# A change to a kernel

A Trainium2 kernel in Tile for eight cores. Each change is traced through the code before it is run; then its result is given, and at the end why.

## The inputs

From the reference program:

~~~python
D_MODEL = 1024
BATCH = 1
SEQ = 512
DEPTH = 1
CONV_WIDTH = 1024
CONV_K = 3
MLSTM_HEADS = 8
MLSTM_DQK = 128
MLSTM_DV = 128
MLSTM_CHUNK = 64
MLSTM_QK_W = MLSTM_HEADS * MLSTM_DQK
MLSTM_V_W = MLSTM_HEADS * MLSTM_DV
RMS_EPS = 1e-6
N_BRANCHES = 2
N_EXPERTS = 64
N_GROUPS = 8
TOPK_GROUPS = 4
GROUP_SCORE_TOPK = 2
TOP_K = 8
D_EXPERT = 256
D_SHARED = 256
ROUTED_SCALE = 2.5
PLE_DIM = 256
ALPHA = (2 * DEPTH) ** 0.25
BETA = (8 * DEPTH) ** -0.25
LN_EPS = 1e-5
IN_WIDTH = 3 * CONV_WIDTH + 2 * MLSTM_QK_W + 2 * MLSTM_V_W + 2 * MLSTM_HEADS + N_BRANCHES * D_MODEL
kernel_name = 'hybrid_conv_mlstm_moe_deepnorm'
_drawn_inputs = setup_float32
def setup_float32(seed: int = 0) -> dict:
    key = jax.random.key(0)
    ks = jax.random.split(key, 32)
    def nrm(k, shape, scale):
        return jax.random.normal(k, shape, jnp.float32) * scale
    H = MLSTM_HEADS
    return {
        'x': nrm(ks[0], (BATCH, SEQ, D_MODEL), 1.0),
        'p': nrm(ks[1], (DEPTH, BATCH, SEQ, PLE_DIM), 1.0),
        'w_in': nrm(ks[2], (DEPTH, D_MODEL, IN_WIDTH), D_MODEL ** -0.5),
        'conv_w': nrm(ks[3], (DEPTH, CONV_K, CONV_WIDTH), CONV_K ** -0.5),
        'b_igate': nrm(ks[4], (DEPTH, H), 0.1),
        'b_fgate': jnp.linspace(3.0, 6.0, H, dtype=jnp.float32)[None, :] + nrm(ks[5], (DEPTH, H), 0.1),
        'mlstm_norm_g': 1.0 + nrm(ks[6], (DEPTH, MLSTM_V_W), 0.02),
        'w_branch_a': nrm(ks[7], (DEPTH, CONV_WIDTH, D_MODEL), BETA * CONV_WIDTH ** -0.5),
        'w_branch_b': nrm(ks[8], (DEPTH, MLSTM_V_W, D_MODEL), BETA * MLSTM_V_W ** -0.5),
        'w_out': nrm(ks[9], (DEPTH, D_MODEL, D_MODEL), BETA * D_MODEL ** -0.5),
        'ln1_g': 1.0 + nrm(ks[10], (DEPTH, D_MODEL), 0.02),
        'ln1_b': nrm(ks[11], (DEPTH, D_MODEL), 0.02),
        'w_router': nrm(ks[12], (DEPTH, D_MODEL, N_EXPERTS), D_MODEL ** -0.5),
        'router_bias': nrm(ks[13], (DEPTH, N_EXPERTS), 0.01),
        'w_exp_gate': nrm(ks[14], (DEPTH, N_EXPERTS, D_MODEL, D_EXPERT), D_MODEL ** -0.5),
        'w_exp_up': nrm(ks[15], (DEPTH, N_EXPERTS, D_MODEL, D_EXPERT), D_MODEL ** -0.5),
        'w_exp_down': nrm(ks[16], (DEPTH, N_EXPERTS, D_EXPERT, D_MODEL), BETA * D_EXPERT ** -0.5),
        'w_sh_gate': nrm(ks[17], (DEPTH, D_MODEL, D_SHARED), D_MODEL ** -0.5),
        'w_sh_up': nrm(ks[18], (DEPTH, D_MODEL, D_SHARED), D_MODEL ** -0.5),
        'w_sh_down': nrm(ks[19], (DEPTH, D_SHARED, D_MODEL), BETA * D_SHARED ** -0.5),
        'w_ple_gate': nrm(ks[20], (DEPTH, D_MODEL, D_MODEL), D_MODEL ** -0.5),
        'w_ple_proj': nrm(ks[21], (DEPTH, PLE_DIM, D_MODEL), BETA * PLE_DIM ** -0.5),
        'ln2_g': 1.0 + nrm(ks[22], (DEPTH, D_MODEL), 0.02),
        'ln2_b': nrm(ks[23], (DEPTH, D_MODEL), 0.02),
    }
def setup_float32(seed=0):
    import zlib
    import numpy as np
    out = dict(_drawn_inputs(seed))
    spreads = {}
    factors = {'b_igate': 64.0, 'mlstm_norm_g': 4.488, 'ln2_g': 7.997, 'ln2_b': 8.225}
    for name, (base, spread) in spreads.items():
        noise = np.random.default_rng([zlib.crc32(name.encode()), seed]).standard_normal(out[name].shape)
        drawn = base * np.exp(spread * noise) if base else spread * noise
        out[name] = __import__('jax').numpy.asarray(drawn.astype(out[name].dtype))
    for name, factor in factors.items():
        out[name] = (out[name] * factor).astype(out[name].dtype)
    return out
def setup_inputs():
    return {k: jnp.asarray(v).astype(jnp.bfloat16) for k, v in setup_float32(0).items()}
~~~

## The kernel

This version passes the check below.

~~~python
from concourse import mybir
import concourse.bass as bass
ACT = mybir.ActivationFunctionType
ALU = mybir.AluOpType
BF = mybir.dt.bfloat16
F32 = mybir.dt.float32
ALPHA = 2.0 ** 0.25
N_CORES = 8
LIMIT = 32
E_SLOTS = 6
CAP = 32
WINDOW = 2400
BEFORE_MX, AFTER_X1 = 15, 0
def input_shard_spec():
    sh = ("core_a", "core_b", "hbm")
    return {
        "conv_w": (None, None, sh),
        "b_igate": (None, sh),
        "b_fgate": (None, sh),
        "mlstm_norm_g": (None, sh),
        "w_branch_a": (None, None, sh),
        "w_branch_b": (None, None, sh),
        "w_exp_gate": (None, sh, None, None),
        "w_exp_up": (None, sh, None, None),
        "w_exp_down": (None, sh, None, None),
        "w_sh_gate": (None, None, sh),
        "w_sh_up": (None, None, sh),
        "w_sh_down": (None, sh, None),
        "w_ple_gate": (None, None, sh),
        "w_ple_proj": (None, None, sh),
    }
def kernel(tc, ins, outs):
    nc = tc.nc
    out = outs[0]
    G = [list(range(N_CORES))]
    pid = nc.sync.partition_id()
    vpid = nc.vector.partition_id()
    def sync_dep(later, earlier, why):
        tc.add_manual_dep(
            later.ins,
            earlier.ins.name,
            mybir.DependencyInfo(mybir.DependencyClass.Sync, mybir.DependencyReason.DATA),
            reason=why,
        )
    with tc.sbuf_pool(name="sb", bufs=1) as sb, tc.psum_pool(name="ps", bufs=8) as psp, tc.manual_schedule():
        def ps(shape, dt=F32, name="ps"):
            return psp.tile(shape, dt, name=name, tag="ps")
        pools = {"cur": sb}
        def P(shape, dt, name, tag=None):
            return sb.tile(shape, dt, name=name, tag=tag or name)
        mixctx = tc.sbuf_pool(name="mix", bufs=1)
        pools["cur"] = mixctx.__enter__()
        def T(shape, dt, name, tag=None, bufs=None):
            kw = {"bufs": bufs} if bufs else {}
            return pools["cur"].tile(shape, dt, name=name, tag=tag or name, **kw)
        x = ins["x"]
        xs = T([128, 4, 1024], BF, "xs", tag="b8a")
        for i in range(4):
            nc.sync.dma_start(out=xs[:, i, :], in_=x[0, 128 * i:128 * (i + 1), :])
        win = P([128, 8, 8, 128], BF, "win", tag="big16b")
        wvg = T([128, 8, 130], BF, "wvg")
        w16 = P([128, 8, 16], BF, "w16")
        Q, K, O, CI, CO, CV, M0, M1, V = range(9)
        col = {CI: 0, CO: 1024, CV: 2048, Q: 3072, K: 4096, V: 5120, O: 6144, M0: 7184, M1: 8208}
        def load_win(b):
            nc.sync.dma_start(
                out=wvg[:, :, 0:128] if b == V else win[:, b],
                in_=ins["w_in"][0, :, bass.ds(pid * 128 + col[b], 128)].rearrange("(k p) c -> p k c", p=128),
            )
        nc.sync.dma_start(out=w16[:], in_=ins["w_in"][0, :, 7168:7184].rearrange("(k p) c -> p k c", p=128))
        load_win(V)
        load_win(O)
        bg = T([128, 2], BF, "bg")
        nc.sync.dma_start(out=bg[:, 0:1], in_=ins["b_igate"][0, :].partition_broadcast(128))
        nc.sync.dma_start(out=bg[:, 1:2], in_=ins["b_fgate"][0, :].partition_broadcast(128))
        load_win(CI)
        load_win(CV)
        load_win(CO)
        cw = T([128, 3], BF, "cw")
        nc.sync.dma_start(out=cw[:], in_=ins["conv_w"][0].rearrange("j c -> c j"))
        load_win(K)
        load_win(Q)
        ngb = T([128, 128], BF, "ngb")
        nc.sync.dma_start(out=ngb[:], in_=ins["mlstm_norm_g"][0, :].partition_broadcast(128))
        load_win(M1)
        load_win(M0)
        wa = T([128, 8, 128], BF, "wa")
        nc.sync.dma_start(out=wa[:], in_=ins["w_branch_a"][0].rearrange("(p k) c -> p k c", k=8))
        wb = T([128, 8, 128], BF, "wb")
        nc.sync.dma_start(out=wb[:], in_=ins["w_branch_b"][0].rearrange("(p k) c -> p k c", k=8))
        lnp = {}
        def load_ln(nm):
            lnp[nm] = P([128, 512], BF, nm)
            for f in range(2):
                load(lnp[nm][64 * f:64 * f + 64, :], ins[nm][0, 512 * f:512 * f + 512].partition_broadcast(64))
        chain = []
        window = [WINDOW]
        def load(out, in_, ns=120):
            d = nc.sync.dma_start(out=out, in_=in_)
            total = ns
            for before, ns_before in reversed(chain):
                if total + ns_before > window[0]:
                    sync_dep(d, before, "keep few loads in flight")
                    break
                total += ns_before
            chain.append((d, ns))
        psb = T([128, 4, 256], BF, "psb")
        load(psb[:], ins["p"][0, 0].rearrange("(p t) c -> p t c", t=4), 760)
        wpp = P([128, 2, 128], BF, "wpp")
        load(wpp[:], ins["w_ple_proj"][0].rearrange("(k p) c -> p k c", p=128))
        load_ln("ln1_g")
        load_ln("ln1_b")
        wrb = P([128, 8, 64], BF, "wrb")
        load(wrb[:].rearrange("p (f c) e -> p f c e", f=2), ins["w_router"][0].rearrange("(f p c) e -> p f c e", f=2, c=4), 370)
        rbb = P([64, 64], BF, "rbb")
        load(rbb[:], ins["router_bias"][0].partition_broadcast(64))
        xres = P([128, 512], BF, "xres")
        for f in range(2):
            load(xres[64 * f:64 * f + 64, :], x[0, bass.ds(pid * 64, 64), 512 * f:512 * f + 512])
        wout = P([128, 8, 1024], BF, "wout", tag="big16")
        for q in range(8):
            load(wout[:, q], ins["w_out"][0, 128 * q:128 * q + 128], 790)
        wpg = P([128, 8, 128], BF, "wpg")
        load(wpg[:], ins["w_ple_gate"][0].rearrange("(p k) c -> p k c", k=8), 760)
        wsgu = P([128, 2, 8, 32], BF, "wsgu")
        load(wsgu[:, 0], ins["w_sh_gate"][0].rearrange("(p k) c -> p k c", k=8))
        load(wsgu[:, 1], ins["w_sh_up"][0].rearrange("(p k) c -> p k c", k=8))
        wg = P([128, 8, 8, 256], BF, "wg")
        wu = P([128, 8, 8, 256], BF, "wu")
        wd = P([128, 8, 2, 1024], BF, "wd")
        wsd = P([128, 1024], BF, "wsd")
        todo = []
        for e in range(8):
            for dst, src in ((wg, "w_exp_gate"), (wu, "w_exp_up"), (wd, "w_exp_down")):
                for h in range(2):
                    if dst is wd:
                        todo.append((wd[:, e, h], ins[src][0, e, 128 * h:128 * h + 128]))
                    else:
                        todo.append((dst[:, e, 4 * h:4 * h + 4], ins[src][0, e].rearrange("(p k) c -> p k c", k=8)[:, 4 * h:4 * h + 4]))
        def load_experts(n, behind=None):
            first = True
            while todo and n:
                d, src = todo.pop(0)
                load(d, src, 790)
                if behind is not None and first:
                    sync_dep(chain[-1][0], behind, "leave the queue to the exchange")
                first = False
                n -= 1
        load_experts(BEFORE_MX)
        ident = P([128, 128], BF, "ident")
        identf = P([128, 128], F32, "identf")
        alphaI = P([128, 2, 128], BF, "alphaI")
        trii = P([128, 128], F32, "trii")
        tris = P([128, 128], BF, "tris")
        onesf = P([128, 128], F32, "onesf")
        pair = P([128, 128], F32, "pair")
        iota = P([128, CAP], F32, "iota")
        half_m = P([128, 1], F32, "half_m")
        warm_in = P([128, 512], BF, "warm_in")
        ones_b = P([128, 1], BF, "ones_b")
        nc.vector.memset(ones_b[:], 1.0)
        eps = P([1, 2], F32, "eps")
        nc.vector.memset(eps[:, 0:1], 0.0)
        nc.vector.memset(eps[:, 1:2], 1e-5)
        negbig = T([1, 512], F32, "negbig", tag="f0")
        nc.vector.memset(warm_in[:], 0.0)
        nc.gpsimd.memset(half_m[:], -0.5)
        nc.gpsimd.memset(onesf[:], 1.0)
        nc.scalar.preload_act_table_set("natural_log_exp_and_others")
        nc.gpsimd.affine_select(out=ident[:], in_=onesf[:], pattern=[[1, 128]], compare_op=ALU.is_equal, fill=0.0, base=0, channel_multiplier=-1)
        nc.gpsimd.affine_select(out=identf[:], in_=onesf[:], pattern=[[1, 128]], compare_op=ALU.is_equal, fill=0.0, base=0, channel_multiplier=-1)
        nc.gpsimd.affine_select(out=trii[:], in_=onesf[:], pattern=[[1, 128]], compare_op=ALU.is_ge, fill=0.0, base=0, channel_multiplier=-1)
        nc.gpsimd.affine_select(out=tris[:], in_=onesf[:], pattern=[[1, 128]], compare_op=ALU.is_gt, fill=0.0, base=0, channel_multiplier=-1)
        nc.gpsimd.iota(iota[:], pattern=[[1, CAP]], base=1, channel_multiplier=0, allow_small_or_imprecise_dtypes=True)
        nc.gpsimd.memset(negbig[:], -3.0e38)
        nc.vector.tensor_tensor(out=pair[:, 0:64], in0=identf[:, 0:64], in1=identf[:, 64:128], op=ALU.add)
        nc.vector.tensor_scalar(out=pair[:, 64:128], in0=pair[:, 0:64], scalar1=0.5, scalar2=None, op0=ALU.mult)
        nc.vector.tensor_scalar(out=pair[:, 0:64], in0=pair[:, 0:64], scalar1=0.5, scalar2=None, op0=ALU.mult)
        nc.vector.tensor_scalar(out=alphaI[:, 0, :], in0=identf[:], scalar1=ALPHA, scalar2=None, op0=ALU.mult)
        nc.vector.scalar_tensor_tensor(out=alphaI[:, 1, :], in0=identf[:], scalar=ALPHA, in1=alphaI[:, 0, :], op0=ALU.mult, op1=ALU.subtract)
        def warm(n, cols=512):
            p = ps([128, 512], name="warm")
            for _ in range(n):
                nc.tensor.matmul(out=p[:, 0:cols], lhsT=ident[:], rhs=warm_in[:, 0:cols], start=True, stop=True)
        warm(5)
        def bcast(dst, src, stream=0, **kw):
            with tc.collective(replica_groups=G, shared_outs=[dst], sems=1, stream=stream) as cc:
                inc = cc.remote_dma_broadcast_einops(dst, src, remote_sem=cc.sems[0], **kw)
                cc.wait_inc(cc.sems[0], inc, acquire=[dst])
        xT = T([128, 8, 512], BF, "xT", tag="b8b")
        bgf = T([128, 2], F32, "bgf")
        va = T([128, 4, 129], BF, "va")
        u = T([128, 514], BF, "u")
        nc.gpsimd.memset(va[:, :, 128:129], 1.0)
        nc.gpsimd.memset(u[:, 0:2], 0.0)
        for i in range(4):
            pt = ps([128, 8, 128], BF)
            for k in range(8):
                nc.tensor.transpose(out=pt[:, k, :], in_=xs[:, i, 128 * k:128 * k + 128], identity=ident[:])
            nc.vector.tensor_copy(xT[:, 0:5, 128 * i:128 * i + 128], pt[:, 0:5])
            nc.scalar.copy(xT[:, 5:8, 128 * i:128 * i + 128], pt[:, 5:8])
            if i == 3:
                nc.vector.tensor_copy(
                    wvg[:, :, 128:130].unsqueeze(3),
                    w16[:].rearrange("p k (g h) -> p k g h", g=2)[:, :, :, bass.ds(vpid, 1)],
                )
        pv = [ps([128, 2, 130], name="pv") for _ in range(2)]
        nc.vector.tensor_copy(bgf[:], bg[:])
        for i in range(4):
            for k in range(8):
                nc.tensor.matmul(out=pv[i // 2][:, i % 2, :], lhsT=xT[:, k, 128 * i:128 * i + 128], rhs=wvg[:, k, :], start=(k == 0), stop=(k == 7))
        gz = T([128, 2, 4], F32, "gz")
        for g in (1, 0):
            for i in range(2):
                nc.vector.tensor_scalar(out=gz[:, g, 2 * i:2 * i + 2], in0=pv[i][:, :, 128 + g], scalar1=bgf[:, g:g + 1], scalar2=None, op0=ALU.add)
        ea = T([128, 4], F32, "ea")
        logf = T([128, 4], F32, "logf")
        nc.vector.scalar_tensor_tensor(out=ea[:], in0=gz[:, 1, :], scalar=-1.0, in1=gz[:, 1, :], op0=ALU.mult, op1=ALU.max)
        nc.scalar.activation(ea[:], ea[:], ACT.Exp, scale=-1.0)
        nc.scalar.activation(ea[:], ea[:], ACT.Ln, bias=1.0)
        nc.scalar.preload_act_table_set("exp_and_others")
        nc.vector.scalar_tensor_tensor(out=logf[:], in0=gz[:, 1, :], scalar=0.0, in1=ea[:], op0=ALU.min, op1=ALU.subtract)
        for i in range(2):
            nc.vector.tensor_copy(va[:, 2 * i:2 * i + 2, 0:128], pv[i][:, :, 0:128])
        ogt = T([128, 4, 128], F32, "ogt", tag="ogt")
        po = ps([128, 4, 128])
        def zo(i):
            for k in range(8):
                nc.tensor.matmul(out=po[:, i, :], lhsT=xT[:, k, 128 * i:128 * i + 128], rhs=win[:, O, k, :], start=(k == 0), stop=(k == 7))
        zo(0)
        zo(1)
        pF = ps([128, 4])
        nc.tensor.matmul(out=pF[:], lhsT=trii[:], rhs=logf[:], start=True, stop=False)
        for d in range(1, 4):
            nc.tensor.matmul(out=pF[:, d:4], lhsT=onesf[:], rhs=logf[:, 0:4 - d], start=False, stop=(d == 3))
        Fc = T([128, 4], F32, "Fc")
        nc.vector.tensor_copy(Fc[:], pF[:])
        av = T([128, 4], F32, "av")
        nc.vector.tensor_tensor(out=av[:], in0=gz[:, 0, :], in1=Fc[:], op=ALU.subtract)
        zo(2)
        paT = ps([1, 512])
        for i in range(4):
            nc.tensor.transpose(out=paT[:, 128 * i:128 * i + 128], in_=av[:, i:i + 1], identity=identf[:])
        Mr = T([1, 512], F32, "Mr", tag="f1")
        nc.vector.tensor_tensor_scan(out=Mr[:], data0=paT[:], data1=negbig[:], initial=-3.0e38, op0=ALU.max, op1=ALU.max)
        zo(3)
        nc.scalar.copy(ogt[:], po[:])
        def zT(b):
            p = ps([128, 512])
            for k in range(8):
                nc.tensor.matmul(out=p[:], lhsT=win[:, b, k, :], rhs=xT[:, k, :], start=(k == 0), stop=(k == 7))
            return p
        cit = T([128, 512], BF, "cit", tag="cit")
        nc.scalar.copy(cit[:], zT(CI)[:])
        pM = ps([128, 512])
        nc.tensor.matmul(out=pM[:], lhsT=onesf[0:1, :], rhs=Mr[:], start=True, stop=True)
        D = []
        for i in range(4):
            Di = T([128, 512 - 128 * i], BF, f"D{i}")
            nc.scalar.activation(Di[:], pM[:, 128 * i:512], ACT.Exp, scale=-1.0, bias=av[:, i:i + 1])
            nc.gpsimd.affine_select(out=Di[:, 0:128], in_=Di[:, 0:128], pattern=[[1, 128]], compare_op=ALU.is_ge, fill=0.0, base=0, channel_multiplier=-1)
            D.append(Di)
        cwf = T([128, 3], F32, "cwf")
        nc.gpsimd.tensor_copy(cwf[:], cw[:])
        nc.vector.tensor_tensor(out=u[:, 2:514], in0=zT(CV)[:], in1=cit[:], op=ALU.mult)
        cvt = T([128, 512], F32, "cvt")
        nc.vector.tensor_scalar(out=cvt[:], in0=u[:, 0:512], scalar1=cwf[:, 0:1], scalar2=None, op0=ALU.mult)
        nc.vector.scalar_tensor_tensor(out=cvt[:], in0=u[:, 1:513], scalar=cwf[:, 1:2], in1=cvt[:], op0=ALU.mult, op1=ALU.add)
        nc.vector.scalar_tensor_tensor(out=cvt[:], in0=u[:, 2:514], scalar=cwf[:, 2:3], in1=cvt[:], op0=ALU.mult, op1=ALU.add)
        kT = T([128, 512], BF, "kT")
        nc.vector.tensor_copy(kT[:], zT(K)[:])
        qT = T([128, 512], BF, "qT")
        nc.scalar.mul(qT[:], zT(Q)[:], 128.0 ** -0.5)
        nc.scalar.activation(ogt[:], ogt[:], ACT.Tanh, scale=0.5)
        wrf = P([128, 8, 64], F32, "wrf")
        nc.gpsimd.tensor_copy(wrf[:], wrb[:])
        rbf = P([64, 64], F32, "rbf")
        nc.gpsimd.tensor_copy(rbf[:], rbb[:])
        ng2 = T([128, 128], F32, "ng2")
        nc.gpsimd.tensor_scalar(out=ng2[:], in0=ngb[:], scalar1=0.5, scalar2=None, op0=ALU.mult)
        pco = ps([128, 512])
        def part(p, b, ks):
            for k in ks:
                nc.tensor.matmul(out=p[:], lhsT=win[:, b, k, :], rhs=xT[:, k, :], start=(k == 0), stop=(k == 7))
        part(pco, CO, range(0, 4))
        W = []
        for i in range(4):
            pS = ps([128, 512 - 128 * i])
            nc.tensor.matmul(out=pS[:], lhsT=kT[:, 128 * i:128 * i + 128], rhs=qT[:, 128 * i:512], start=True, stop=True)
            Wi = T([128, 512 - 128 * i], BF, f"W{i}")
            nc.vector.tensor_tensor(out=Wi[:], in0=pS[:], in1=D[i][:], op=ALU.mult)
            W.append(Wi)
        pMt = ps([128, 4])
        for i in range(4):
            nc.tensor.matmul(out=pMt[:, i:i + 1], lhsT=Mr[:, 128 * i:128 * i + 128], rhs=onesf[0:1, 0:1], start=True, stop=True)
        enm = T([128, 4], F32, "enm")
        nc.vector.tensor_tensor(out=enm[:], in0=pMt[:], in1=Fc[:], op=ALU.add)
        nc.scalar.activation(enm[:], enm[:], ACT.Exp, scale=-1.0)
        part(pco, CO, range(4, 8))
        nc.gpsimd.tensor_scalar(out=ogt[:], in0=ogt[:], scalar1=1.0, scalar2=None, op0=ALU.add)
        nc.gpsimd.tensor_tensor(out=ogt[:], in0=ogt[:], in1=ng2[:].unsqueeze(1).to_broadcast([128, 4, 128]), op=ALU.mult)
        pnd = [ps([128, 2, 129]), ps([128, 2, 129])]
        for j in range(4):
            for i in range(j + 1):
                nc.tensor.matmul(out=pnd[j // 2][:, j % 2, :], lhsT=W[i][:, 128 * (j - i):128 * (j - i) + 128], rhs=va[:, i, :], start=(i == 0), stop=(i == j))
        yaT = T([128, 512], BF, "yaT")
        nc.vector.tensor_tensor(out=yaT[:], in0=pco[:], in1=cvt[:], op=ALU.mult)
        yaA = T([128, 8, 512], BF, "yaA", tag="b8a")
        ybT = T([128, 512], BF, "ybT", tag="cit")
        gt0 = T([128, 512], BF, "gt0")
        gt1 = T([128, 512], BF, "gt1")
        ybA = wd[:, 6:8].rearrange("p e f c -> p (e f c)").rearrange("p (k t) -> p k t", k=8)
        bcast(yaA[:], yaT[:], repeat="R (p k) f -> S (R p) k f", sizes={"k": 8})
        pm1 = ps([128, 512])
        part(pm1, M1, range(8))
        ssq = T([128, 4], F32, "ssq")
        junk = T([128, 128], F32, "junk")
        den = T([128, 4], F32, "den")
        t2 = T([128, 4], F32, "t2")
        for h in range(2):
            nc.scalar.activation(den[:, 2 * h:2 * h + 2], pnd[h][:, :, 128], ACT.Abs)
        for j in range(4):
            nc.scalar.activation(junk[:], pnd[j // 2][:, j % 2, 0:128], ACT.Square, scale=128.0 ** -0.5, accum_out=ssq[:, j:j + 1])
        nc.vector.tensor_tensor(out=den[:], in0=den[:], in1=enm[:], op=ALU.max)
        nc.vector.scalar_tensor_tensor(out=t2[:], in0=den[:], scalar=1e-6, in1=den[:], op0=ALU.mult, op1=ALU.mult)
        nc.vector.tensor_tensor(out=t2[:], in0=t2[:], in1=ssq[:], op=ALU.add)
        cxb = tc.collective(replica_groups=G, shared_outs=[ybA], sems=1, stream=1)
        ccb = cxb.__enter__()
        sc = T([128, 4], F32, "sc")
        nc.gpsimd.tensor_tensor(out=sc[:], in0=t2[:], in1=half_m[:].to_broadcast([128, 4]), op=ALU.pow)
        nc.scalar.activation(gt1[:], pm1[:], ACT.Tanh, scale=0.5)
        pm0 = ps([128, 512])
        part(pm0, M0, range(0, 5))
        yb = T([128, 4, 128], BF, "yb")
        pyT = ps([128, 4, 128], BF)
        for h in range(2):
            nc.vector.tensor_tensor(out=ogt[:, 2 * h:2 * h + 2, :], in0=pnd[h][:, :, 0:128], in1=ogt[:, 2 * h:2 * h + 2, :], op=ALU.mult)
        for j in range(4):
            nc.vector.tensor_scalar(out=yb[:, j, :], in0=ogt[:, j, :], scalar1=sc[:, j:j + 1], scalar2=None, op0=ALU.mult)
            nc.tensor.transpose(out=pyT[:, j, :], in_=yb[:, j, :], identity=ident[:])
        nc.vector.tensor_copy(ybT[:].rearrange("p (j c) -> p j c", j=4), pyT[:])
        part(pm0, M0, range(5, 8))
        nc.scalar.activation(gt0[:], pm0[:], ACT.Tanh, scale=0.5)
        nc.scalar.preload_act_table_set("silu_and_others")
        pA = ps([128, 512])
        for k in range(8):
            nc.tensor.matmul(out=pA[:], lhsT=wa[:, k, :], rhs=yaA[:, k, :], start=(k == 0), stop=(k == 7))
        pT = T([128, 2, 4, 128], BF, "pT")
        ppt = ps([128, 2, 4, 128], BF)
        for kk in range(2):
            for t in range(4):
                nc.tensor.transpose(out=ppt[:, kk, t, :], in_=psb[:, t, 128 * kk:128 * kk + 128], identity=ident[:])
        nc.scalar.copy(pT[:], ppt[:])
        inc = ccb.remote_dma_broadcast_einops(ybA, ybT[:], remote_sem=ccb.sems[0], repeat="R (p k) f -> S (R p) k f", sizes={"k": 8})
        ccb.wait_inc(ccb.sems[0], inc, acquire=[ybA])
        cxb.__exit__(None, None, None)
        for g in (gt0, gt1):
            nc.gpsimd.tensor_scalar(out=g[:], in0=g[:], scalar1=0.5, scalar2=0.5, op0=ALU.mult, op1=ALU.add)
        mxa = T([128, 512], F32, "mxa", tag="f0")
        nc.vector.tensor_tensor(out=mxa[:], in0=gt0[:], in1=pA[:], op=ALU.mult)
        pgb = ps([128, 2, 4, 128], BF)
        for n, nm in enumerate(("ln1_g", "ln1_b")):
            for c in range(4):
                nc.tensor.transpose(out=pgb[:, n, c, :], in_=lnp[nm][:].rearrange("q (p c) -> q c p", c=4)[:, c, :], identity=ident[:])
        gbT = T([128, 2, 4, 2, 64], F32, "gbT", tag="gbT")
        nc.scalar.copy(gbT[:].rearrange("p n c f q -> p (n c f q)"), pgb[:].rearrange("p n c q -> p (n c q)"))
        wrg = P([128, 8, 64], F32, "wrg")
        for f in range(2):
            nc.vector.tensor_tensor(
                out=wrg[:, 4 * f:4 * f + 4, :], in0=wrf[:, 4 * f:4 * f + 4, :],
                in1=gbT[:, 0, :, f, :], op=ALU.mult)
        ph = [ps([128, 256]), ps([128, 256])]
        for h in range(2):
            for f in range(2):
                for n in range(2):
                    nc.tensor.matmul(out=ph[h][64 * f:64 * f + 64, :], lhsT=alphaI[:, n, 64 * f:64 * f + 64], rhs=xres[:, 256 * h:256 * h + 256], start=(n == 0), stop=False)
        warm(4)
        mxb = T([128, 512], F32, "mxb", tag="f1")
        mx = T([128, 512], BF, "mx", tag="kT")
        pB = [ps([128, 256]), ps([128, 256])]
        for h in range(2):
            for k in range(8):
                nc.tensor.matmul(out=pB[h][:], lhsT=wb[:, k, :], rhs=ybA[:, k, 256 * h:256 * h + 256], start=(k == 0), stop=(k == 7))
        for h in range(2):
            hs = slice(256 * h, 256 * h + 256)
            nc.vector.tensor_tensor(out=mxb[:, hs], in0=gt1[:, hs], in1=pB[h][:], op=ALU.mult)
            nc.vector.tensor_tensor(out=mx[:, hs], in0=mxa[:, hs], in1=mxb[:, hs], op=ALU.add)
        mxA = T([128, 8, 64], BF, "mxA")
        bcast(mxA[:], mx[:], rearrange="R q (S a) -> S q R a")
        ppj = ps([128, 4, 128])
        for t in range(4):
            for kk in range(2):
                nc.tensor.matmul(out=ppj[:, t, :], lhsT=pT[:, kk, t, :], rhs=wpp[:, kk, :], start=(kk == 0), stop=(kk == 1))
        ppr = P([128, 4, 128], F32, "ppr")
        nc.scalar.mul(ppr[:], ppj[:], 0.5)
        psum_gb = ps([64, 2, 64])
        for n in range(2):
            for f in range(2):
                for c in range(4):
                    nc.tensor.matmul(out=psum_gb[:, n, :], lhsT=gbT[:, n, c, f, :], rhs=wrf[:, 4 * f + c, :], start=(f == 0 and c == 0), stop=(f == 1 and c == 3))
        gbw = P([64, 2, 64], F32, "gbw")
        nc.vector.tensor_scalar(out=gbw[:, 0, :], in0=psum_gb[:, 0, :], scalar1=-1.0, scalar2=None, op0=ALU.mult)
        nc.vector.tensor_copy(gbw[:, 1, :], psum_gb[:, 1, :])
        for h in range(2):
            for k in range(8):
                for f in range(2):
                    lo = 512 * f + 256 * h
                    nc.tensor.matmul(out=ph[h][64 * f:64 * f + 64, :], lhsT=mxA[:, k, :], rhs=wout[:, k, lo:lo + 256], start=False, stop=(k == 7))
        mixctx.__exit__(None, None, None)
        moectx = tc.sbuf_pool(name="moe", bufs=1, reuse_waits="tile")
        pools["cur"] = moectx.__enter__()
        def layer_norm(pin, g, b, tagp, pieces):
            pmm = ps([128, 2], name="pmm")
            nc.tensor.matmul(out=pmm[:], lhsT=onesf[0:1, :], rhs=eps[:], start=True, stop=False)
            st = T([128, len(pieces), 6], F32, tagp + "st")
            for n in range(len(pieces)):
                nc.vector.bn_stats(out=st[:, n, :], in_=pin[n])
            mv = T([128, 2], F32, tagp + "mv")
            nc.vector.bn_aggr(out=mv[:], in_=st[:])
            nc.vector.scalar_tensor_tensor(out=mv[:, 1:2], in0=mv[:, 0:1], scalar=mv[:, 0:1], in1=mv[:, 1:2], op0=ALU.mult, op1=ALU.add)
            nc.tensor.matmul(out=pmm[:], lhsT=pair[:], rhs=mv[:], start=False, stop=True)
            mm = T([128, 2], F32, tagp + "mm")
            nc.vector.tensor_copy(mm[:], pmm[:])
            va_ = T([128, 1], F32, tagp + "va")
            nc.vector.scalar_tensor_tensor(out=va_[:], in0=mm[:, 0:1], scalar=mm[:, 0:1], in1=mm[:, 1:2], op0=ALU.mult, op1=ALU.subtract, reverse1=True)
            rs = T([128, 1], F32, tagp + "rs")
            nc.gpsimd.tensor_tensor(out=rs[:], in0=va_[:], in1=half_m[:], op=ALU.pow)
            c = T([128, 512], F32, tagp + "c")
            for n, (c0, w) in enumerate(pieces):
                hs = slice(c0, c0 + w)
                nc.vector.scalar_tensor_tensor(out=c[:, hs], in0=pin[n], scalar=mm[:, 0:1], in1=g[:, hs], op0=ALU.subtract, op1=ALU.mult)
            return mm, rs, c
        r1 = T([128, 512], F32, "r1")
        pxt = ps([128, 4, 128])
        xrT = T([128, 4, 128], F32, "xrT")
        for h in range(2):
            nc.scalar.copy(r1[:, 256 * h:256 * h + 256], ph[h][:])
        for c in range(4):
            nc.tensor.transpose(out=pxt[:, c, :], in_=r1[:].rearrange("q (p c) -> q c p", c=4)[:, c, :], identity=identf[:])
        nc.scalar.copy(xrT[:], pxt[:])
        mm1, rs1, c1 = layer_norm([ph[0][:], ph[1][:]], lnp["ln1_g"], lnp["ln1_b"], "n1", ((0, 256), (256, 256)))
        plg = ps([64, 64])
        for c in range(4):
            for f in range(2):
                nc.tensor.matmul(out=plg[:], lhsT=xrT[:, c, 64 * f:64 * f + 64], rhs=wrg[:, 4 * f + c, :], start=(c == 0 and f == 0), stop=(c == 3 and f == 1))
        x1 = T([128, 512], F32, "x1")
        x1b = T([128, 512], BF, "x1b")
        x1A = T([128, 4, 1024], BF, "x1A", tag="d8")
        gA = P([128, 4, 8], BF, "gA")
        cx = tc.collective(replica_groups=G, shared_outs=[x1A[:], gA[:]], sems=2)
        cc = cx.__enter__()
        inc = 0
        for h in range(2):
            hs = slice(256 * h, 256 * h + 256)
            nc.vector.scalar_tensor_tensor(out=x1b[:, hs], in0=c1[:, hs], scalar=rs1[:], in1=lnp["ln1_b"][:, hs], op0=ALU.mult, op1=ALU.add)
            for f in range(2):
                lo = 512 * f + 256 * h
                inc += cc.remote_dma_broadcast_einops(
                    x1A[:, :, lo:lo + 256], x1b[64 * f:64 * f + 64, hs], remote_sem=cc.sems[0],
                    repeat="R (p t) f -> S (R p) t f", sizes={"t": 4})
        cc.wait_inc(cc.sems[0], inc, acquire=[x1A[:]])
        load_experts(AFTER_X1, cc.last_trigger)
        lg = T([64, 64], F32, "lg")
        nc.vector.scalar_tensor_tensor(out=lg[:], in0=gbw[:, 0, :], scalar=mm1[0:64, 0:1], in1=plg[:], op0=ALU.mult, op1=ALU.add)
        nc.vector.scalar_tensor_tensor(out=lg[:], in0=lg[:], scalar=rs1[0:64, :], in1=gbw[:, 1, :], op0=ALU.mult, op1=ALU.add)
        sco = T([64, 64], F32, "sco")
        nc.scalar.activation(sco[:], lg[:], ACT.Tanh, scale=0.5)
        nc.vector.tensor_scalar(out=sco[:], in0=sco[:], scalar1=0.5, scalar2=0.5, op0=ALU.mult, op1=ALU.add)
        sel = T([64, 64], F32, "sel")
        nc.vector.tensor_tensor(out=sel[:], in0=sco[:], in1=rbf[:], op=ALU.add)
        srt = T([64, 8, 8], F32, "srt")
        for g in range(8):
            nc.vector.max(out=srt[:, g, :], in_=sel[:, 8 * g:8 * g + 8])
        gsc = T([64, 8], F32, "gsc")
        nc.vector.tensor_tensor(out=gsc[:], in0=srt[:, :, 0], in1=srt[:, :, 1], op=ALU.add)
        gso = T([64, 8], F32, "gso")
        nc.vector.max(out=gso[:], in_=gsc[:])
        gpen = T([64, 8], F32, "gpen")
        nc.vector.tensor_scalar(out=gpen[:], in0=gsc[:], scalar1=gso[:, 3:4], scalar2=-1.0e30, op0=ALU.is_lt, op1=ALU.mult)
        selm = T([64, 8, 8], F32, "selm")
        nc.vector.tensor_tensor(out=selm[:], in0=sel[:].rearrange("p (g e) -> p g e", g=8), in1=gpen[:].unsqueeze(2).to_broadcast([64, 8, 8]), op=ALU.add)
        top = T([64, 8], F32, "top")
        nc.vector.max(out=top[:], in_=selm[:].rearrange("p g e -> p (g e)"))
        wsel = T([64, 64], F32, "wsel")
        nc.vector.scalar_tensor_tensor(out=wsel[:], in0=selm[:].rearrange("p g e -> p (g e)"), scalar=top[:, 7:8], in1=sco[:], op0=ALU.is_ge, op1=ALU.mult)
        wsum = T([64, 1], F32, "wsum")
        nc.vector.reduce_sum(out=wsum[:], in_=wsel[:], axis=mybir.AxisListType.X)
        wrec = T([64, 1], F32, "wrec")
        nc.vector.reciprocal(wrec[:], wsum[:])
        gat = T([64, 64], BF, "gat")
        nc.vector.tensor_scalar(out=gat[:], in0=wsel[:], scalar1=wrec[:], scalar2=2.5, op0=ALU.mult, op1=ALU.mult)
        inc = cc.remote_dma_broadcast_einops(gA[:], gat[:], remote_sem=cc.sems[1], rearrange="R (p t) (S e) -> S (R p) t e", sizes={"t": 4})
        cc.wait_inc(cc.sems[1], inc, acquire=[gA[:]])
        window[0] = 4000
        load_experts(6, cc.last_trigger)
        for t in range(4):
            load(wsd[32 * t:32 * t + 32, :], ins["w_sh_down"][0])
        load_ln("ln2_g")
        load_ln("ln2_b")
        load_experts(48)
        cx.__exit__(None, None, None)
        warm(16)
        x1T = T([128, 8, 4, 128], BF, "x1T", tag="c8")
        for t in range(4):
            pt = ps([128, 8, 128], BF)
            for k in range(8):
                nc.tensor.transpose(out=pt[:, k, :], in_=x1A[:, t, :].rearrange("p (d k) -> p k d", k=8)[:, k, :], identity=ident[:])
            nc.vector.tensor_copy(x1T[:, 0:5, t, :], pt[:, 0:5])
            nc.scalar.copy(x1T[:, 5:8, t, :], pt[:, 5:8])
        ppg = ps([128, 4, 128])
        def ple_gate(ts):
            for t in ts:
                for k in range(8):
                    nc.tensor.matmul(out=ppg[:, t, :], lhsT=x1T[:, k, t, :], rhs=wpg[:, k, :], start=(k == 0), stop=(k == 7))
        ple_gate((0,))
        msk = T([128, 4, 8], BF, "msk")
        nc.vector.tensor_scalar(out=msk[:], in0=gA[:], scalar1=0.0, scalar2=None, op0=ALU.is_gt)
        ppos = ps([128, 64])
        nc.tensor.matmul(out=ppos[:, 0:32], lhsT=tris[:], rhs=msk[:].rearrange("p t e -> p (t e)"), start=True, stop=True)
        nc.tensor.matmul(out=ppos[0:1, 32:64], lhsT=ones_b[:], rhs=msk[:].rearrange("p t e -> p (t e)"), start=True, stop=True)
        ple_gate((1, 2))
        GT = T([128, 9, 128], BF, "GT")
        pos = T([128, 32], F32, "pos")
        nc.vector.scalar_tensor_tensor(out=pos[:], in0=ppos[:, 0:32], scalar=1.0, in1=msk[:].rearrange("p t e -> p (t e)"), op0=ALU.add, op1=ALU.mult)
        count = T([1, 32], F32, "count")
        nc.scalar.copy(count[:], ppos[0:1, 32:64])
        S = T([128, 32, CAP], BF, "S")
        SW = T([128, 32, CAP], BF, "SW")
        for t in range(4):
            sl = slice(8 * t, 8 * t + 8)
            nc.vector.tensor_tensor(
                out=S[:, sl, :], in0=iota[:].unsqueeze(1).to_broadcast([128, 8, CAP]),
                in1=pos[:, sl].unsqueeze(2).to_broadcast([128, 8, CAP]), op=ALU.is_equal)
            nc.gpsimd.tensor_tensor(
                out=SW[:, sl, :], in0=S[:, sl, :],
                in1=gA[:, t, :].unsqueeze(2).to_broadcast([128, 8, CAP]), op=ALU.mult)
        xe = P([128, 8, 4, 256], BF, "xe", tag="big16")
        n_ev = 0
        for tp in range(2):
            for k in range(8):
                pg = ps([128, 2, 256])
                for tt in range(2):
                    t = 2 * tp + tt
                    nc.tensor.matmul(out=pg[:, tt, :], lhsT=x1A[:, t, :].rearrange("p (d k) -> p k d", k=8)[:, k, :], rhs=S[:, 8 * t:8 * t + 8, :].rearrange("p e c -> p (e c)"), start=True, stop=True)
                eng = nc.vector.tensor_copy if n_ev % 2 == 1 and n_ev != 15 else nc.scalar.copy
                n_ev += 1
                eng(xe[:, k, 2 * tp:2 * tp + 2, :], pg[:])
        ple_gate((3,))
        plt = T([128, 4, 128], F32, "plt")
        nc.scalar.activation(plt[:], ppg[:], ACT.Tanh, scale=0.5)
        psh = ps([128, 2, 128])
        for gu in range(2):
            for k in range(8):
                for t in range(4):
                    nc.tensor.matmul(out=psh[32 * t:32 * t + 32, gu, :], lhsT=wsgu[:, gu, k, :], rhs=x1T[:, k, t, :], start=(k == 0), stop=(k == 7))
        shs = T([128, 128], F32, "shs")
        nc.scalar.activation(shs[:], psh[:, 0, :], ACT.Silu)
        nc.vector.tensor_tensor(out=GT[:, 8, :], in0=shs[:], in1=psh[:, 1, :], op=ALU.mult)
        nc.vector.scalar_tensor_tensor(out=x1[:], in0=c1[:], scalar=rs1[:], in1=lnp["ln1_b"][:], op0=ALU.mult, op1=ALU.add)
        ple = T([128, 4, 128], BF, "ple")
        nc.vector.scalar_tensor_tensor(out=ple[:], in0=plt[:], scalar=1.0, in1=ppr[:], op0=ALU.add, op1=ALU.mult)
        pleA = T([64, 8, 128], BF, "pleA")
        bcast(pleA[:], ple[:], rearrange="R (S p) t c -> S (p t) R c", sizes={"t": 4})
        oe = P([128, 8, 1024], BF, "oe", tag="big16b")
        r2 = T([128, 512], F32, "r2")
        def gate_up(e):
            pgu = ps([128, 2, 2, 4, CAP])
            for gu, w in ((0, wg), (1, wu)):
                for f in range(2):
                    for k in range(8):
                        nc.tensor.matmul(out=pgu[:, gu, f], lhsT=w[:, e, k, 128 * f:128 * f + 128], rhs=xe[:, k, :, CAP * e:CAP * e + CAP], start=(k == 0), stop=(k == 7))
            sg = T([128, 2, 128], BF, "sg", bufs=2)
            nc.scalar.activation(sg[:], pgu[:, 0].rearrange("p f t c -> p f (t c)"), ACT.Silu)
            hT = T([128, 2, 128], BF, "hT", bufs=2)
            nc.vector.tensor_tensor(out=hT[:], in0=sg[:], in1=pgu[:, 1].rearrange("p f t c -> p f (t c)"), op=ALU.mult)
            return hT
        def down(e, hT):
            for hf in range(2):
                pd = ps([128, 512])
                for f in range(2):
                    nc.tensor.matmul(out=pd[:], lhsT=hT[:, f, :], rhs=wd[:, e, f, 512 * hf:512 * hf + 512], start=(f == 0), stop=(f == 1))
                eng = nc.vector.tensor_copy if hf == 0 else nc.scalar.copy
                eng(oe[:, e, 512 * hf:512 * hf + 512], pd[:])
        def crowded():
            yy = P([128, 4, 1024], F32, "yy", tag="big16")
            gres = T([128, 4, 8], F32, "gres")
            g2 = T([128, 4, 8], F32, "g2")
            diag = T([128, 8, 128], BF, "diag", tag="xrT")
            sgx = T([128, 512], BF, "sgx", tag="x1b")
            hx = T([128, 4, 2, 128], BF, "hx", tag="r1")
            done = E_SLOTS
            with tc.If(most > LIMIT):
                nc.vector.scalar_tensor_tensor(out=gres[:], in0=pos[:].rearrange("p (t e) -> p t e", t=4), scalar=CAP + 0.5, in1=gA[:], op0=ALU.is_gt, op1=ALU.mult)
                for t in range(4):
                    for j in range(4):
                        nc.sync.dma_start(out=g2[32 * t:32 * t + 32, j, :], in_=gres[32 * j:32 * j + 32, t, :])
                nc.vector.memset(diag[:], 0.0)
                with tc.For_i(0, 4) as j:
                    for t in range(4):
                        ts = slice(32 * t, 32 * t + 32)
                        nc.vector.tensor_copy(diag[ts, 0:done, ts], GT[ts, 0:done, bass.ds(32 * j, 32)])
                    with tc.For_i(0, 2) as hf:
                        pc = ps([128, 512])
                        for e in range(done):
                            nc.tensor.matmul(out=pc[:], lhsT=diag[:, e, :], rhs=oe[:, e, bass.ds(512 * hf, 512)], start=(e == 0), stop=(e == done - 1))
                        nc.vector.tensor_copy(yy[:, bass.ds(j, 1), bass.ds(512 * hf, 512)].squeeze(1), pc[:])
                with tc.For_i(0, 8) as e:
                    ne = nc.values_load(fulli[:, bass.ds(e, 1)], min_val=0, max_val=128)
                    with tc.If(ne > CAP):
                        with tc.For_i(0, 2) as f:
                            pgx = ps([128, 512])
                            pux = ps([128, 512])
                            for w, pp in ((wg, pgx), (wu, pux)):
                                for k in range(8):
                                    nc.tensor.matmul(out=pp[:], lhsT=w[:, bass.ds(e, 1), k, bass.ds(128 * f, 128)].squeeze(1), rhs=x1T[:, k].rearrange("p t c -> p (t c)"), start=(k == 0), stop=(k == 7))
                            nc.scalar.activation(sgx[:], pgx[:], ACT.Silu)
                            nc.vector.tensor_tensor(out=hx[:, :, bass.ds(f, 1)].squeeze(2).rearrange("p j (t c) -> p t j c", t=4), in0=sgx[:].rearrange("p (t j c) -> p t j c", t=4, j=4), in1=pux[:].rearrange("p (t j c) -> p t j c", t=4, j=4), op=ALU.mult)
                        with tc.For_i(0, 4) as j:
                            for hf in range(2):
                                pd = ps([128, 512])
                                for f in range(2):
                                    nc.tensor.matmul(out=pd[:], lhsT=hx[:, bass.ds(j, 1), f].squeeze(1), rhs=wd[:, bass.ds(e, 1), f, 512 * hf:512 * hf + 512].squeeze(1), start=(f == 0), stop=(f == 1))
                                ys = yy[:, bass.ds(j, 1), 512 * hf:512 * hf + 512].squeeze(1)
                                nc.vector.scalar_tensor_tensor(out=ys, in0=pd[:], scalar=g2[:, bass.ds(j, 1), bass.ds(e, 1)].squeeze(1), in1=ys, op0=ALU.mult, op1=ALU.add)
                nc.vector.tensor_copy(oe[:, 0:4, :], yy[:])
                nc.vector.memset(GT[:, 0:done, :], 0.0)
                for t in range(4):
                    ts = slice(32 * t, 32 * t + 32)
                    for j in range(4):
                        nc.vector.tensor_copy(GT[ts, j, 32 * j:32 * j + 32], ident[ts, ts])
        prev = gate_up(0)
        for e in range(1, 8):
            cur = gate_up(e)
            if e == 7:
                crowded()
            down(e - 1, prev)
            prev = cur
            if e == 1:
                pGT = ps([128, 8, 128], BF)
                for ee in range(8):
                    for t in range(4):
                        nc.tensor.transpose(out=pGT[32 * t:32 * t + 32, ee, :], in_=SW[:, 8 * t + ee, :], identity=ident[:], tile_position=(0, 32 * t))
                nc.vector.tensor_copy(GT[:, 0:8, :], pGT[:])
            if e == 2:
                ppl = ps([128, 512])
                for f in range(2):
                    nc.tensor.matmul(out=ppl[64 * f:64 * f + 64, :], lhsT=ident[0:64, 0:64], rhs=pleA[:, 4 * f:4 * f + 4, :].rearrange("p r c -> p (r c)"), start=True, stop=True, tile_position=(0, 64 * f))
                nc.vector.scalar_tensor_tensor(out=r2[:], in0=x1[:], scalar=ALPHA, in1=ppl[:], op0=ALU.mult, op1=ALU.add)
            if e == 3:
                full = T([1, 9], F32, "full")
                nc.vector.tensor_reduce(out=full[:, 0:8], in_=count[:].rearrange("p (t e) -> p e t", t=4), axis=mybir.AxisListType.X, op=ALU.max)
                nc.vector.tensor_reduce(out=full[:, 8:9], in_=full[:, 0:8], axis=mybir.AxisListType.X, op=ALU.max)
                fulli = T([1, 16], mybir.dt.int32, "fulli")
                nc.vector.tensor_copy(fulli[:, 0:9], full[:])
            if e == 5:
                most = nc.values_load(fulli[:, 8:9], min_val=0, max_val=128)
        down(7, prev)
        yr = T([128, 8, 512], BF, "yr", tag="d8")
        fin = T([128, 4, 1024], BF, "fin", tag="c8")
        pieces = ((0, 256), (256, 128), (384, 128))
        cx = tc.collective(replica_groups=G, shared_outs=[yr[:], fin[:]], sems=5)
        cc = cx.__enter__()
        for n, (c0, w) in enumerate(pieces):
            py = [ps([128, 2, w], name=f"py{n}{t}") for t in range(4)]
            def cols(a):
                return a.rearrange("p (h f) -> p h f", h=2)[:, :, c0:c0 + w]
            for e in range(9):
                for t in range(4):
                    ts = slice(32 * t, 32 * t + 32)
                    nc.tensor.matmul(out=py[t][:], lhsT=GT[ts, (e + 8) % 9, :], rhs=cols(wsd[ts, :] if e == 0 else oe[ts, e - 1, :]), start=(e == 0), stop=(e == 8), tile_position=(32 * t, 0))
            yp = T([128, 4, 2, w], BF, f"yp{n}")
            for t in range(4):
                eng = nc.vector.tensor_copy if t % 2 == 0 else nc.scalar.copy
                eng(yp[:, t], py[t][:])
            inc = 0
            for hf in range(2):
                inc += cc.remote_dma_broadcast_einops(yr[64 * hf:64 * hf + 64, :, c0:c0 + w], yp[:, :, hf, :], remote_sem=cc.sems[n], rearrange="R (S p) t f -> S (p t) R f", sizes={"t": 4})
            cc.wait_inc(cc.sems[n], inc, acquire=[yr[:, :, c0:c0 + w]])
        pr = []
        for n, (c0, w) in enumerate(pieces):
            pr.append(ps([128, w], name="pr"))
            for hf in range(2):
                hs = slice(64 * hf, 64 * hf + 64)
                nc.tensor.matmul(out=pr[n][hs, :], lhsT=identf[hs, hs], rhs=r2[hs, c0:c0 + w], start=True, stop=False, tile_position=(64 * hf, 64 * hf))
        for n, (c0, w) in enumerate(pieces):
            for R in range(8):
                for hf in range(2):
                    hs = slice(64 * hf, 64 * hf + 64)
                    nc.tensor.matmul(out=pr[n][hs, :], lhsT=ident[hs, hs], rhs=yr[hs, R, c0:c0 + w], start=False, stop=(R == 7), tile_position=(64 * hf, 64 * hf))
        mm2, rs2, c2 = layer_norm([p[:] for p in pr], lnp["ln2_g"], lnp["ln2_b"], "n2", pieces)
        o2 = T([128, 512], BF, "o2")
        for h in range(2):
            hs = slice(256 * h, 256 * h + 256)
            nc.vector.scalar_tensor_tensor(out=o2[:, hs], in0=c2[:, hs], scalar=rs2[:], in1=lnp["ln2_b"][:, hs], op0=ALU.mult, op1=ALU.add)
            inc = 0
            for f in range(2):
                lo = 512 * f + 256 * h
                inc += cc.remote_dma_broadcast_einops(
                    fin[:, :, lo:lo + 256], o2[64 * f:64 * f + 64, hs], remote_sem=cc.sems[3 + h],
                    repeat="R (p t) f -> S (R p) t f", sizes={"t": 4})
            cols = fin[:].rearrange("p t (f c) -> p t f c", f=2)[:, :, :, hs]
            cc.wait_inc(cc.sems[3 + h], inc, acquire=[cols])
        cx.__exit__(None, None, None)
        for h in range(2):
            hs = slice(256 * h, 256 * h + 256)
            nc.sync.dma_start(
                out=out[0].rearrange("(p t) (f c) -> p t f c", t=4, f=2)[:, :, :, hs],
                in_=fin[:].rearrange("p t (f c) -> p t f c", f=2)[:, :, :, hs])
        moectx.__exit__(None, None, None)
~~~

## The check

Each version is built for the chip and then run in the instruction-level simulator with its race detector on. The run must end, and the outputs must be finite and agree with the reference within bounds. A version can fail by a data race, a semaphore race, a deadlock, NaN or inf, wrong values, a read of memory that it has not written, or a refusal by the build. The simulator fills memory that was never written with NaN and refuses most reads of bytes that still belong to an earlier tile. Tile gives a tile its slot at its first write; tiles of one tag take their slots in the order in which the code first writes them, while other ready work may be reordered; a deadlock over slots is found when the kernel is built.

## Change 1, to the kernel above

~~~diff
--- before.py
+++ after.py
@@ -1,5 +1,6 @@
 from concourse import mybir
 import concourse.bass as bass
+from concourse.libnrt import CoreAddress, get_dma_mask_from_physical, logical_to_physical_core_id
 ACT = mybir.ActivationFunctionType
 ALU = mybir.AluOpType
 BF = mybir.dt.bfloat16
@@ -656,7 +657,7 @@
                 most = nc.values_load(fulli[:, 8:9], min_val=0, max_val=128)
         down(7, prev)
         yr = T([128, 8, 512], BF, "yr", tag="d8")
-        fin = T([128, 4, 1024], BF, "fin", tag="c8")
+        fin = T([128, 8, 512], BF, "fin", tag="c8")
         pieces = ((0, 256), (256, 128), (384, 128))
         cx = tc.collective(replica_groups=G, shared_outs=[yr[:], fin[:]], sems=5)
         cc = cx.__enter__()
@@ -692,18 +693,24 @@
         for h in range(2):
             hs = slice(256 * h, 256 * h + 256)
             nc.vector.scalar_tensor_tensor(out=o2[:, hs], in0=c2[:, hs], scalar=rs2[:], in1=lnp["ln2_b"][:, hs], op0=ALU.mult, op1=ALU.add)
-            inc = 0
+        for arm in tc.SwitchCoreId([mybir.EngineType.Pool]):
+            rank = arm.logical % 8
+            chip = [logical_to_physical_core_id(arm.logical - rank + r, arm.node_id_4) for r in range(8)]
+            to = CoreAddress.from_physical(chip[0])
+            for h in range(2):
+                hs = slice(256 * h, 256 * h + 256)
+                cc.remote_dma(
+                    fin[:, rank, hs], o2[:, hs], remote_sem=cc.sems[3 + h], pid=to.pnc, routing_id=arm.pa.rid,
+                    dma_engine_mask=get_dma_mask_from_physical(chip[rank], chip[0]))
+            if rank == 0:
+                total = sum(get_dma_mask_from_physical(c, chip[0]).bit_count() for c in chip)
+                for h in range(2):
+                    cc.wait_inc(cc.sems[3 + h], total, acquire=[fin[:, :, 256 * h:256 * h + 256]])
+        cx.__exit__(None, None, None)
+        for h in range(2):
+            hs = slice(256 * h, 256 * h + 256)
             for f in range(2):
-                lo = 512 * f + 256 * h
-                inc += cc.remote_dma_broadcast_einops(
-                    fin[:, :, lo:lo + 256], o2[64 * f:64 * f + 64, hs], remote_sem=cc.sems[3 + h],
-                    repeat="R (p t) f -> S (R p) t f", sizes={"t": 4})
-            cols = fin[:].rearrange("p t (f c) -> p t f c", f=2)[:, :, :, hs]
-            cc.wait_inc(cc.sems[3 + h], inc, acquire=[cols])
-        cx.__exit__(None, None, None)
-        for h in range(2):
-            hs = slice(256 * h, 256 * h + 256)
-            nc.sync.dma_start(
-                out=out[0].rearrange("(p t) (f c) -> p t f c", t=4, f=2)[:, :, :, hs],
-                in_=fin[:].rearrange("p t (f c) -> p t f c", f=2)[:, :, :, hs])
+                nc.sync.dma_start(
+                    out=out[0].rearrange("(r q) (f c) -> q r f c", r=8, f=2)[:, :, f, hs],
+                    in_=fin[64 * f:64 * f + 64, :, hs])
         moectx.__exit__(None, None, None)
~~~

### Trace

1. The hunks, in order.
- Import: adds `CoreAddress`, `get_dma_mask_from_physical` and `logical_to_physical_core_id`; no buffers.
- `fin`: `[128, 4, 1024]` becomes `[128, 8, 512]` BF, still tag "c8" (shared with `x1T`), still in `shared_outs` with `sems=5`.
- Last exchange: the four broadcasts of `o2` quarters become two `cc.remote_dma` calls per core, from `o2[:, hs]` to `fin[:, rank, hs]`, inside `tc.SwitchCoreId([Pool])`, all aimed at `chip[0]`; semaphores 3 and 4. `wait_inc` now stands under `if rank == 0`.
- Output: two DMAs become four, reading `fin[64 * f:64 * f + 64, :, hs]`, after `cx.__exit__`.

2. Size of `fin`. Before: 4 x 1024 x 2 = 8192 bytes per partition. After: 8 x 512 x 2 = 8192. `x1T` is 8 x 4 x 128 x 2 = 8192. The slot does not grow, so space closes.

3. Do the values land in the right place? `o2` partition 64f+q, column c holds local row q, feature 512f+c, as the removed code shows: `lo = 512 * f + 256 * h` from `o2[64 * f:64 * f + 64, hs]`. The removed path put row q = 4p+t of core R at partition 16R+p, slot t, then token 4(16R+p)+t = 64R+q. The new path puts it in `fin[64f+q, R, c]`, and the output view `"(r q) (f c) -> q r f c"` with r=8 sends it to token 64r+q.
First trip (r=0, q=0, f=0): token 0, features 0 to 255 for h=0. Middle (r=3, q=10, f=1, h=0): partition 74, token 202, features 512 to 767. Last (r=7, q=63, f=1, h=1): partition 127, token 511, features 768 to 1023. Both sides are [64, 8, 256]. Layout is right for a core whose `fin` is full.

4. Is the dtype or partition rule broken? `o2` and `fin` are both BF, so no cast. The output source has partitions in dim 0, 64 of them, and its later dims step within the row (512, 1). This meets the Trainium skill's rule that an SBUF operand's partitions come from dim 0 alone. The shapes close.

5. Is `o2` complete before the sends? The first `h` loop now holds only the vector writes of `o2[:, 0:256]` and `o2[:, 256:512]`; the arms follow and read `o2[:, hs]`. Both are tile accesses that Tile tracks. No write of `o2` comes after. This closes.

6. Semaphore counts on rank 0. Each sender's engine mask is `get_dma_mask_from_physical(chip[rank], chip[0])`, and `total` sums the bit counts over all eight `c in chip`, including the self-send `c = chip[0]`. `sems[3]` gets h=0 from every core, `sems[4]` gets h=1. If each engine in a mask posts one, each wait meets exactly its own increments, since h=0 and h=1 do not share a semaphore. The definition of the increment is not printed; the arithmetic is consistent on its face. Semaphores 0 to 2 still belong to `yr`. No mixed wait is found.

7. Rank 0's slot reuse: may a peer write `fin` while core 0 still reads `x1T`? The last read of `x1T` is in `gate_up`'s fallback `crowded()` and in the shared-expert matmuls, ahead of the collective that names `fin[:]` in `shared_outs`. That collective still covers both tiles, and the passing broadcast wrote the same region under it. How `remote_dma` ties to the readiness of its target is not shown in the printed lines, so nothing is concluded against it.

8. Who writes `fin` on ranks 1 to 7? The destination is always `to = CoreAddress.from_physical(chip[0])`, via `pid=to.pnc`. Walk the arms:
- rank 0: sends to core 0, slice 0; then waits for `total` on both semaphores and acquires `fin[:, :, 0:256]` and `fin[:, :, 256:512]`.
- rank 3: sends to core 0, slice 3, twice. Nothing addresses core 3. `if rank == 0` is false, so no wait and no acquire.
- rank 7: likewise, slice 7 of core 0.
So on seven cores no instruction and no remote DMA writes any byte of the local `fin`. The removed broadcasts did: `S (R p) t f` with `repeat` delivered each quarter to every core.

9. Does something stop ranks 1 to 7 from reading it? The output code stands after `cx.__exit__(None, None, None)`, outside the `for arm` loop and outside any rank test: `nc.sync.dma_start(out=..., in_=fin[64 * f:64 * f + 64, :, hs])`. All four DMAs run on every core. On core 3 the first one reads `fin[0:64, :, 0:256]`: 64 partitions, 8 runs of 512 bytes. Those bytes last belonged to `x1T` in slot "c8", written by the `x1T[:, 0:5, t, :]` and `x1T[:, 5:8, t, :]` copies. `shared_outs` names the tile but writes no data in it.

10. What does the read meet? If the slot still counts as `x1T`, it is a read of an earlier tile's bytes, which the simulator refuses. If the slot passed to `fin` at the collective, it is a tile never written on that core. Either way the read is of bytes that `fin` does not own or never received. It does not depend on timing. If neither were caught, seven cores would emit transposed `x1` data in place of the result, finite but wrong; whether only core 0's output is compared is not shown.

11. Remaining places. Cores 1 to 7 leave the collective without waiting on semaphores 3 and 4, which nothing increments there, so no hang arises. `SwitchCoreId` under Pool alone leaves the sync engine's DMAs common to all cores, which confirms step 9. Whether the builder accepts an acquire in one arm only is not visible.

12. Weighing. Core 0's gather looks sound in layout and counts. The certain fault is the unguarded read of `fin` on the seven cores that nobody writes to; it comes on every schedule. Wrong values, or a pass if only core 0 mattered and the read went unnoticed, rank behind it. The forecast is a refused read of unwritten or stale tile bytes at the output DMA.

Verdict before the run: it reads memory that it has not written, or goes out of bounds (chance of passing: 15 in 100).

### Result

The version read memory that it had not written, or went out of bounds.

~~~text
concourse.bass_interp.WorkerFailure: Worker process crashed during simulation: 2 (exit code 1), 3 (exit code 1), 4 (exit code 1), 5 (exit code 1), 6 (exit code 1), 7 (exit code 1), 8 (exit code 1)
Worker 2 raised RuntimeError: Attempt to read data for sbuf tensor fin_1674 (id: 156) accessed memory that's potentially conflicting with
- x1T_855 (line 56, id: 117)
(The other workers' errors are in this exception's `raised`, and on stderr.)
~~~

## Why change 1 failed

Another version passed the same check. Against the failing version:

~~~diff
--- before.py
+++ after.py
@@ -707,7 +707,8 @@
                 for h in range(2):
                     cc.wait_inc(cc.sems[3 + h], total, acquire=[fin[:, :, 256 * h:256 * h + 256]])
         cx.__exit__(None, None, None)
-        for h in range(2):
+        with tc.If(pid == 0):
+          for h in range(2):
             hs = slice(256 * h, 256 * h + 256)
             for f in range(2):
                 nc.sync.dma_start(
~~~

On every core the first output DMA reads `fin[64 * f:64 * f + 64, :, hs]`, but both `cc.remote_dma` calls are addressed to `to = CoreAddress.from_physical(chip[0])`. Only rank 0's `fin` is filled: eight slices, two halves each. On the other seven cores nothing, local or remote, writes it. Tag "c8" held `x1T` before `fin`, and nothing wrote `fin` on these cores, so the read meets bytes that still belong to `x1T`. The message names that pair for worker 2; workers 2 to 8, seven in all, failed and worker 1 is not listed, which fits rank 0 being worker 1. The other six texts are not printed.

The deciding rule, most reads of bytes that still belong to an earlier tile are refused, this DMA's read among them, comes from the check and the message. The missing writer comes from the code. In the kernel above, the broadcasts with `S (R p) t f` filled `fin` on every core.

Hunk 1 puts the DMAs under `with tc.If(pid == 0):`, so the seven cores no longer read. That is a cure for the read; those cores then store nothing.

On a chip the seven cores would store stale `x1T` bytes to their `out`. The code does not show whether `out` is shared or whether only rank 0's copy counts, so the harm to the result stays open (not run).

The trace in hindsight. The forecast was right. Steps 8 and 9 decided it: seven cores with no writer of `fin`, and four output DMAs on every core.

Step 11 is false at "without waiting on semaphores 3 and 4, which nothing increments there": the join pads the other arms up to the largest total, so a read of the acquired `fin` after it waits for that count, which the padding meets. Step 8 has the same slip: in rank 0's arm nothing "waits for `total`", since `cc.wait_inc` only declares the count and the later reads of `fin` wait for it, and for rank 3 "no wait and no acquire" holds inside its arm only, not for the output DMAs after the join. Step 8's main point, that nothing writes `fin` on those seven cores, and step 11's conclusion of no hang both stand.

The counts hold: 8192 bytes for `fin` and for `x1T`, and runs of 256 x 2 = 512 bytes. Step 6 rested on a guess about the mask's increments, and step 7 left open how `remote_dma` ties to the readiness of its target.

The message shows that the bytes still counted as `x1T`; it does not show whether the slot had passed to `fin`. The build accepted the acquire in one arm.

To carry over. When an all-core broadcast becomes a gather to one core, list every later read of the destination tile and check that it runs only on the core that receives, or on a core that itself writes the bytes read; a wait declared in one arm does not fill the tile elsewhere.
